# Differential-attention scores: low-half query matmuls of the two latent key chunks reworked as 64-row tiles, with the key hi/lo layout adjusted to match

A Trainium2 kernel in Tile, reviewed for correctness before it was run.

## The reference

~~~python
import math
import jax
import jax.numpy as jnp
from jax import lax
import numpy as np
D_MODEL = 1024
BATCH = 1
SEQ = 1024
DEPTH = 2
CTX_LEN = 256
GRID_W = 64
EPS = 1e-6
ROPE_BASE = 10000.0
CHUNK = 128
Q_BLOCK = 128
D_MIX = 2 * D_MODEL
ATT_QK_DIM = 64
ATT_V_DIM = 2 * ATT_QK_DIM
ATT_WIDTH = D_MODEL // 2
ATT_HEADS = ATT_WIDTH // ATT_V_DIM
SSD_HEAD_DIM = 64
SSD_WIDTH = D_MODEL
SSD_HEADS = SSD_WIDTH // SSD_HEAD_DIM
SSD_GROUPS = 2
SSD_HPG = SSD_HEADS // SSD_GROUPS
SSD_STATE = 128
SSD_CONV = 3
SSD_CONV_DIM = SSD_WIDTH + 2 * SSD_GROUPS * SSD_STATE
RET_WIDTH = D_MODEL // 2
RET_HEADS = 4
RET_V_DIM = RET_WIDTH // RET_HEADS
RET_QK_DIM = RET_V_DIM // 2
RET_DECAY_EXP_FWD = (5.0, 6.0, 7.0, 8.0)
RET_DECAY_EXP_BWD = (5.5, 6.5, 7.5, 8.5)
IN_SPLITS = (ATT_HEADS * 2 * ATT_QK_DIM, ATT_HEADS * 2 * ATT_QK_DIM, ATT_WIDTH, ATT_WIDTH,
             SSD_CONV_DIM, 2 * SSD_HEADS, SSD_WIDTH,
             RET_HEADS * RET_QK_DIM, RET_HEADS * RET_QK_DIM, RET_WIDTH, RET_WIDTH)
D_IN_PROJ = sum(IN_SPLITS)
kernel_name = 'hybrid_diffusion_parallel_heads'
def rms_norm(x, gain=None):
    xf = x.astype(jnp.float32)
    y = xf * lax.rsqrt(jnp.mean(xf * xf, axis=-1, keepdims=True) + EPS)
    if gain is not None:
        y = y * gain.astype(jnp.float32)
    return y.astype(x.dtype)
def split_columns(t, sizes):
    parts, off = [], 0
    for s in sizes:
        parts.append(t[..., off:off + s])
        off += s
    return parts
def axial_rope_table(n_rows, dim):
    row = jnp.repeat(jnp.arange(n_rows, dtype=jnp.float32), GRID_W)
    col = jnp.tile(jnp.arange(GRID_W, dtype=jnp.float32), n_rows)
    n_freq = dim // 4
    inv_freq = ROPE_BASE ** (-jnp.arange(n_freq, dtype=jnp.float32) / n_freq)
    ang = jnp.concatenate([row[:, None] * inv_freq, col[:, None] * inv_freq], axis=-1)
    return jnp.cos(ang), jnp.sin(ang)
def apply_rope(x, cos, sin):
    shape = (1, x.shape[1]) + (1,) * (x.ndim - 3) + (cos.shape[-1],)
    cs = cos.reshape(shape).astype(x.dtype)
    sn = sin.reshape(shape).astype(x.dtype)
    x1, x2 = jnp.split(x, 2, axis=-1)
    return jnp.concatenate([x1 * cs - x2 * sn, x1 * sn + x2 * cs], axis=-1)
def depthwise_centred_conv(u, w, b):
    pad = (w.shape[0] - 1) // 2
    y = lax.conv_general_dilated(u, w[:, None, :].astype(u.dtype), window_strides=(1,),
                                 padding=[(pad, pad)], dimension_numbers=('NWC', 'WIO', 'NWC'),
                                 feature_group_count=u.shape[-1])
    return jax.nn.silu(y + b.astype(u.dtype))
def diff_attention(q, k, v, lam):
    s = jnp.einsum('bqhmd,bkhmd->bhmqk', q, k).astype(jnp.float32) * (ATT_QK_DIM ** -0.5)
    p = jax.nn.softmax(s, axis=-1)
    a = p[:, :, 0] - lam * p[:, :, 1]
    return jnp.einsum('bhqk,bkhe->bqhe', a.astype(v.dtype), v)
def diff_attention_blocked(q, k, v, lam):
    b, L = q.shape[:2]
    qb = jnp.moveaxis(q.reshape((b, L // Q_BLOCK, Q_BLOCK) + q.shape[2:]), 1, 0)
    o = lax.map(lambda qq: diff_attention(qq, k, v, lam), qb)
    return jnp.moveaxis(o, 0, 1).reshape(b, L, ATT_HEADS, ATT_V_DIM)
def chunked_scan(q, k, v, log_a, s0, want_y):
    b, L, g, n = q.shape
    hg, p = v.shape[-2:]
    nc = L // CHUNK
    qc = q.reshape(b, nc, CHUNK, g, n)
    kc = k.reshape(b, nc, CHUNK, g, n)
    vc = v.reshape(b, nc, CHUNK, g, hg, p)
    cum = jnp.cumsum(log_a.astype(jnp.float32).reshape(b, nc, CHUNK, g, hg), axis=2)
    total = cum[:, :, -1]
    to_end = jnp.exp(total[:, :, None] - cum)
    chunk_states = jnp.einsum('bcjgn,bcjgh,bcjghp->bcghnp', kc, to_end, vc).astype(jnp.float32)
    def step(s, inp):
        st, tot = inp
        return jnp.exp(tot)[..., None, None] * s + st, s
    s_final, s_in = lax.scan(step, s0, (jnp.moveaxis(chunk_states, 1, 0), jnp.moveaxis(total, 1, 0)))
    if not want_y:
        return None, s_final
    s_in = jnp.moveaxis(s_in, 0, 1)
    lower = jnp.tril(jnp.ones((CHUNK, CHUNK), dtype=bool))[:, :, None, None]
    seg = cum[:, :, :, None] - cum[:, :, None]
    decay = jnp.exp(jnp.where(lower, seg, -jnp.inf))
    scores = jnp.einsum('bcign,bcjgn->bcijg', qc, kc)
    y = (jnp.einsum('bcijg,bcijgh,bcjghp->bcighp', scores, decay, vc)
         + jnp.einsum('bcign,bcigh,bcghnp->bcighp', qc, jnp.exp(cum), s_in))
    return y.reshape(b, L, g, hg, p), s_final
def bidirectional_scan(q, k, v_f, v_b, la_f, la_b, s0_f, s0_b, want_y):
    y_f, s_f = chunked_scan(q, k, v_f, la_f, s0_f, want_y)
    fl = lambda a: jnp.flip(a, axis=1)
    y_b, s_b = chunked_scan(fl(q), fl(k), fl(v_b), fl(la_b), s0_b, want_y)
    y = y_f + fl(y_b) if want_y else None
    return y, s_f, s_b
def retention_log_decay(exps):
    return jnp.log1p(-jnp.exp2(-jnp.asarray(exps, dtype=jnp.float32)))
def hybrid_layer(x, ctx, c, c_ctx, w_ada, b_ada, w_in, w_out, attn_q_norm, attn_k_norm,
                 lambda_q1, lambda_k1, lambda_q2, lambda_k2, attn_subln,
                 ssd_conv_w, ssd_conv_b, ssd_dt_bias, ssd_a_log, ssd_d, ssd_norm, ret_norm,
                 lam_init, cos, sin, need_ctx):
    bsz = x.shape[0]
    shift, scale, gate = jnp.split(jax.nn.silu(c) @ w_ada + b_ada, 3, axis=-1)
    shift_c, scale_c, gate_c = jnp.split(jax.nn.silu(c_ctx) @ w_ada + b_ada, 3, axis=-1)
    h = rms_norm(x) * (1 + scale[:, None]) + shift[:, None]
    hc = rms_norm(ctx) * (1 + scale_c) + shift_c
    aq, ak, av, ag, xbc, dtr, z, rq, rk, rv, rg = split_columns(h @ w_in, IN_SPLITS)
    aq_c, ak_c, av_c, ag_c, xbc_c, dtr_c, z_c, rq_c, rk_c, rv_c, rg_c = split_columns(hc @ w_in, IN_SPLITS)
    lam = (jnp.exp(jnp.sum(lambda_q1 * lambda_k1)) - jnp.exp(jnp.sum(lambda_q2 * lambda_k2))
           + lam_init).astype(jnp.float32)
    def attn_heads(t, gain):
        return rms_norm(t.reshape(bsz, t.shape[1], ATT_HEADS, 2, ATT_QK_DIM), gain)
    def attn_out(o, g):
        o = rms_norm(o, attn_subln) * (1.0 - lam_init)
        return o.reshape(bsz, o.shape[1], ATT_WIDTH) * jax.nn.silu(g)
    k_c = attn_heads(ak_c, attn_k_norm)
    v_c = av_c.reshape(bsz, -1, ATT_HEADS, ATT_V_DIM)
    q_l = apply_rope(attn_heads(aq, attn_q_norm), cos, sin)
    k_l = apply_rope(attn_heads(ak, attn_k_norm), cos, sin)
    v_l = av.reshape(bsz, -1, ATT_HEADS, ATT_V_DIM)
    attn_lat = attn_out(diff_attention_blocked(q_l, jnp.concatenate([k_l, k_c], axis=1),
                                               jnp.concatenate([v_l, v_c], axis=1), lam), ag)
    def ssd_prep(xbc_t, dtr_t):
        u = depthwise_centred_conv(xbc_t, ssd_conv_w, ssd_conv_b)
        L = u.shape[1]
        xs, bm, cm = split_columns(u, (SSD_WIDTH, SSD_GROUPS * SSD_STATE, SSD_GROUPS * SSD_STATE))
        xs = xs.reshape(bsz, L, SSD_GROUPS, SSD_HPG, SSD_HEAD_DIM)
        bm = bm.reshape(bsz, L, SSD_GROUPS, SSD_STATE)
        cm = cm.reshape(bsz, L, SSD_GROUPS, SSD_STATE)
        dt = jax.nn.softplus(dtr_t.astype(jnp.float32).reshape(bsz, L, 2, SSD_HEADS) + ssd_dt_bias)
        la = (dt * -jnp.exp(ssd_a_log)).reshape(bsz, L, 2, SSD_GROUPS, SSD_HPG)
        dt = dt.reshape(bsz, L, 2, SSD_GROUPS, SSD_HPG)
        return (xs, bm, cm, xs * dt[:, :, 0, ..., None], xs * dt[:, :, 1, ..., None],
                la[:, :, 0], la[:, :, 1])
    def ssd_out(y, xs, z_t):
        L = y.shape[1]
        y = y + xs * ssd_d.reshape(SSD_GROUPS, SSD_HPG, 1)
        y = y.reshape(bsz, L, SSD_WIDTH) * jax.nn.silu(z_t)
        y = rms_norm(y.reshape(bsz, L, SSD_GROUPS, SSD_WIDTH // SSD_GROUPS)).reshape(bsz, L, SSD_WIDTH)
        return y * ssd_norm
    zero_s = jnp.zeros((bsz, SSD_GROUPS, SSD_HPG, SSD_STATE, SSD_HEAD_DIM), jnp.float32)
    xs_c, bm_c, cm_c, vf_c, vb_c, laf_c, lab_c = ssd_prep(xbc_c, dtr_c)
    ys_c, ssd_sf, ssd_sb = bidirectional_scan(cm_c, bm_c, vf_c, vb_c, laf_c, lab_c, zero_s, zero_s, need_ctx)
    xs_l, bm_l, cm_l, vf_l, vb_l, laf_l, lab_l = ssd_prep(xbc, dtr)
    ys_l, _, _ = bidirectional_scan(cm_l, bm_l, vf_l, vb_l, laf_l, lab_l, ssd_sf, ssd_sb, True)
    ssd_lat = ssd_out(ys_l, xs_l, z)
    ret_la_f = retention_log_decay(RET_DECAY_EXP_FWD)[:, None]
    ret_la_b = retention_log_decay(RET_DECAY_EXP_BWD)[:, None]
    def ret_prep(q_t, k_t, v_t, rope):
        L = q_t.shape[1]
        q = q_t.reshape(bsz, L, RET_HEADS, RET_QK_DIM)
        k = k_t.reshape(bsz, L, RET_HEADS, RET_QK_DIM) * (RET_QK_DIM ** -0.5)
        if rope:
            q, k = apply_rope(q, cos, sin), apply_rope(k, cos, sin)
        v = v_t.reshape(bsz, L, RET_HEADS, 1, RET_V_DIM)
        shp = (bsz, L, RET_HEADS, 1)
        return q, k, v, jnp.broadcast_to(ret_la_f, shp), jnp.broadcast_to(ret_la_b, shp)
    def ret_out(y, g):
        L = y.shape[1]
        y = rms_norm(y.reshape(bsz, L, RET_HEADS, RET_V_DIM), ret_norm).reshape(bsz, L, RET_WIDTH)
        return y * jax.nn.silu(g)
    zero_r = jnp.zeros((bsz, RET_HEADS, 1, RET_QK_DIM, RET_V_DIM), jnp.float32)
    q_rc, k_rc, v_rc, lf_rc, lb_rc = ret_prep(rq_c, rk_c, rv_c, False)
    yr_c, ret_sf, ret_sb = bidirectional_scan(q_rc, k_rc, v_rc, v_rc, lf_rc, lb_rc, zero_r, zero_r, need_ctx)
    q_rl, k_rl, v_rl, lf_rl, lb_rl = ret_prep(rq, rk, rv, True)
    yr_l, _, _ = bidirectional_scan(q_rl, k_rl, v_rl, v_rl, lf_rl, lb_rl, ret_sf, ret_sb, True)
    ret_lat = ret_out(yr_l, rg)
    mix = jnp.concatenate([attn_lat, ssd_lat, ret_lat], axis=-1).astype(x.dtype)
    x_new = x + gate[:, None] * (mix @ w_out)
    if not need_ctx:
        return x_new, None
    attn_ctx = attn_out(diff_attention(attn_heads(aq_c, attn_q_norm), k_c, v_c, lam), ag_c)
    mix_c = jnp.concatenate([attn_ctx, ssd_out(ys_c, xs_c, z_c), ret_out(yr_c, rg_c)], axis=-1).astype(ctx.dtype)
    ctx_new = ctx + gate_c * (mix_c @ w_out)
    return x_new, ctx_new
def setup_inputs(seed: int = 0) -> dict:
    key = jax.random.key(seed)
    ks = jax.random.split(key, 24)
    f32 = jnp.float32
    def nrm(k, shape, s):
        return jax.random.normal(k, shape, f32) * s
    log_lo, log_hi = math.log(1e-3), math.log(1e-1)
    dt = jnp.exp(jax.random.uniform(ks[15], (DEPTH, 2, SSD_HEADS), f32) * (log_hi - log_lo) + log_lo)
    return {
        'x': nrm(ks[0], (BATCH, SEQ, D_MODEL), 1.0),
        'c': nrm(ks[1], (BATCH, D_MODEL), 1.0),
        'ctx': nrm(ks[2], (BATCH, CTX_LEN, D_MODEL), 1.0),
        'c_ctx': nrm(ks[3], (D_MODEL,), 1.0),
        'w_ada': nrm(ks[4], (DEPTH, D_MODEL, 3 * D_MODEL), 0.5 * D_MODEL ** -0.5),
        'b_ada': nrm(ks[5], (DEPTH, 3 * D_MODEL), 0.02),
        'w_in': nrm(ks[6], (DEPTH, D_MODEL, D_IN_PROJ), D_MODEL ** -0.5),
        'w_out': nrm(ks[7], (DEPTH, D_MIX, D_MODEL), D_MIX ** -0.5),
        'attn_q_norm': 1.0 + nrm(ks[8], (DEPTH, ATT_QK_DIM), 0.02),
        'attn_k_norm': 1.0 + nrm(ks[9], (DEPTH, ATT_QK_DIM), 0.02),
        'lambda_q1': nrm(ks[10], (DEPTH, ATT_QK_DIM), 0.1),
        'lambda_k1': nrm(ks[11], (DEPTH, ATT_QK_DIM), 0.1),
        'lambda_q2': nrm(ks[12], (DEPTH, ATT_QK_DIM), 0.1),
        'lambda_k2': nrm(ks[13], (DEPTH, ATT_QK_DIM), 0.1),
        'attn_subln': 1.0 + nrm(ks[14], (DEPTH, ATT_V_DIM), 0.02),
        'ssd_conv_w': nrm(ks[16], (DEPTH, SSD_CONV, SSD_CONV_DIM), SSD_CONV ** -0.5),
        'ssd_conv_b': nrm(ks[17], (DEPTH, SSD_CONV_DIM), 0.02),
        'ssd_dt_bias': dt + jnp.log(-jnp.expm1(-dt)),
        'ssd_a_log': jnp.log(jax.random.uniform(ks[18], (DEPTH, 2, SSD_HEADS), f32, 1.0, 16.0)),
        'ssd_d': 1.0 + nrm(ks[19], (DEPTH, SSD_HEADS), 0.1),
        'ssd_norm': 1.0 + nrm(ks[20], (DEPTH, SSD_WIDTH), 0.02),
        'ret_norm': 1.0 + nrm(ks[21], (DEPTH, RET_V_DIM), 0.02),
    }
def reference(x, c, ctx, c_ctx, w_ada, b_ada, w_in, w_out, attn_q_norm, attn_k_norm,
              lambda_q1, lambda_k1, lambda_q2, lambda_k2, attn_subln,
              ssd_conv_w, ssd_conv_b, ssd_dt_bias, ssd_a_log, ssd_d, ssd_norm, ret_norm):
    n_rows = x.shape[1] // GRID_W
    cos, sin = axial_rope_table(n_rows, ATT_QK_DIM)
    for layer in range(DEPTH):
        lam_init = 0.8 - 0.6 * math.exp(-0.3 * layer)
        x, ctx = hybrid_layer(x, ctx, c, c_ctx, w_ada[layer], b_ada[layer], w_in[layer], w_out[layer],
                              attn_q_norm[layer], attn_k_norm[layer], lambda_q1[layer], lambda_k1[layer],
                              lambda_q2[layer], lambda_k2[layer], attn_subln[layer],
                              ssd_conv_w[layer], ssd_conv_b[layer], ssd_dt_bias[layer], ssd_a_log[layer],
                              ssd_d[layer], ssd_norm[layer], ret_norm[layer],
                              lam_init, cos, sin, layer < DEPTH - 1)
    return x
_drawn_inputs = setup_inputs
def setup_inputs(seed=0):
    import zlib
    import numpy as np
    out = dict(_drawn_inputs(seed))
    spreads = {}
    factors = {'attn_q_norm': 8.0,
     'attn_k_norm': 8.0,
     'lambda_q1': 8.0,
     'lambda_k1': 8.0,
     'lambda_q2': 27.196,
     'lambda_k2': 8.0,
     'attn_subln': 33.96,
     'ssd_conv_b': 7.063,
     'ssd_d': 3.272,
     'ssd_norm': 8.0,
     'ret_norm': 27.274}
    for name, (base, spread) in spreads.items():
        noise = np.random.default_rng([zlib.crc32(name.encode()), seed]).standard_normal(out[name].shape)
        drawn = base * np.exp(spread * noise) if base else spread * noise
        out[name] = jnp.asarray(drawn.astype(out[name].dtype))
    for name, factor in factors.items():
        out[name] = (out[name] * factor).astype(out[name].dtype)
    return out
~~~

## The kernel before

This version passed the check below.

Parts that the change does not touch are left out, as marked.

~~~python
import itertools
import math
from contextlib import ExitStack
import concourse.bass as bass
import concourse.tile as tile
from concourse import mybir
from concourse._compat import with_exitstack
F32 = mybir.dt.float32
F32R = mybir.dt.float32r
I32 = mybir.dt.int32
AF = mybir.ActivationFunctionType
ALU = mybir.AluOpType
AX = mybir.AxisListType
PSUM = bass.MemoryType.PSUM
DRAM = bass.MemoryType.DRAM
P = 128
DEPTH = 2
DM = 1024
LAT = 1024
TOK = 1280
NT = TOK // P
NLT = LAT // P
KT = DM // P
CHUNKS = ((0, 512), (512, 512), (1024, 256))
ORDER = (0, 2, 1)
EPS = 1e-6
N_W = 24
ROWS = dict(dt=0, al=32, qn=64, kn=128, lam=192)
N_ROWS = 448
COLS = dict(cw=0, cb=36, sn=48, dd=56, ba=64, sub=88, ret=89)
N_COLS = 90
NU = 16
NW = 8
RAW = 3
SPREAD = 1
AHEAD = 9
SHARE = ((11, 21, 44, 36, 22, 14, 44, 34, 13, 65, 52, 65, 65, 62, 88), (10, 40, 26, 24, 34, 26, 39, 26, 22, 46, 46, 59, 45, 78, 26))
LAG = 2
LATE = (1, 0, 1, 3, 2, 2, 2, 2, 1, 1, 1, 1, 3)
PJ = 1
PN = 3
# ... lines 42 to 45 left out
class Net:
    def __init__(self, tc, ctx, a, outs):
        self.tc, self.nc, self.a, self.outs = tc, tc.nc, a, outs
        ep = ctx.enter_context
        self.act_p = ep(tc.tile_pool(name="act", bufs=1))
        self.w_p = ep(tc.tile_pool(name="wgt", bufs=2))
        self.u_p = ep(tc.tile_pool(name="unit", bufs=NU))
        self.s_p = ep(tc.tile_pool(name="work", bufs=NW))
        self.c_p = ep(tc.tile_pool(name="const", bufs=1))
        self.t_p = ep(tc.tile_pool(name="tiny", bufs=2))
        self.d_p = ep(tc.tile_pool(name="dram", bufs=1, space=DRAM))
        self.ps_mm = ep(tc.tile_pool(name="ps_mm", bufs=2, space=PSUM))
        self.ps_s = ep(tc.tile_pool(name="ps_s", bufs=3, space=PSUM))
        self.ps_t = ep(tc.tile_pool(name="ps_t", bufs=2, space=PSUM))
        self.ps_o = ep(tc.tile_pool(name="ps_o", bufs=1, space=PSUM))
# ... lines 61 to 68 left out
        self.wu = []
        self.alive = False
        self.x1k = {}
    def nm(self, s):
        self.uid += 1
        return f"{s}_{self.uid}"
    def unit(self, nm, shape=(P, TOK), dt=F32):
        return self.u_p.tile(list(shape), dt, tag="u", name=self.nm(nm))
    def work(self, nm, shape=(P, 512), dt=F32):
        return self.s_p.tile(list(shape), dt, tag="w", name=self.nm(nm))
    def tiny(self, nm, n, dt=F32, bufs=2):
        return self.t_p.tile([P, n], dt, tag=nm, name=self.nm(nm), bufs=bufs)
    def const(self, nm, shape, dt=F32):
        return self.c_p.tile(list(shape), dt, tag=nm, name=nm)
    def pmm(self):
        return self.ps_mm.tile([P, 512], F32, tag="mm", name=self.nm("mm"))
    def pss(self):
        return self.ps_s.tile([P, 512], F32, tag="s", name=self.nm("s"))
    def pst(self):
        return self.ps_t.tile([P, 512], F32, tag="t", name=self.nm("t"))
    def pso(self):
        return self.ps_o.tile([P, 512], F32, tag="o", name=self.nm("o"))
# ... lines 91 to 120 left out
    def transposes(self, srcs, sink):
        i = 0
        while i < len(srcs):
            n = min(4, len(srcs) - i)
            ps = self.pst()
            for j in range(n):
                self.nc.tensor.transpose(ps[:, j * P:(j + 1) * P], srcs[i + j], self.ident)
            sink(i, n, ps)
            i += n
# ... lines 130 to 144 left out
    def layer_params(self, l):
# ... lines 146 to 148 left out
        keep = self.c_p.tile([P, 192], F32, tag="keep", name=f"keep{l}")
# ... lines 150 to 165 left out
        self.nlam = self.c_p.tile([P, 1], F32, tag="nlam", name=f"nlam{l}")
        nc.vector.tensor_tensor(out=self.nlam, in0=ex[:, 1:2], in1=ex[:, 0:1], op=ALU.subtract)
        nc.vector.tensor_scalar(out=self.nlam, in0=self.nlam, scalar1=-lam_init, scalar2=None, op0=ALU.add)
        self.gcol = self.c_p.tile([P, 2], F32, tag="gcol", name=f"gcol{l}")
        for j, f in enumerate((0.5 * (1.0 - lam_init), 0.5)):
            nc.vector.tensor_scalar(out=self.gcol[:, j:j + 1], in0=self.cc_[l][0][:, COLS["sub"] + j:COLS["sub"] + j + 1],
                                    scalar1=f, scalar2=None, op0=ALU.mult)
        self.rg = self.c_p.tile([P, 2, NT], F32, tag="rg", name=f"rg{l}")
    def layer_cols(self, l):
        nc = self.nc
        cols = self.c_p.tile([P, N_COLS], F32, tag=f"cols{l}", name=f"cols{l}")
# ... lines 177 to 192 left out
    def ada(self, l, ns):
        nc = self.nc
        cols = self.cc_[l][0]
        if l not in self.ada_t:
            self.ada_t[l] = self.c_p.tile([P, 24, 2], F32, tag=f"ada{l}", name=f"ada{l}")
        out = self.ada_t[l]
        for n in ns:
            w = self.next_w()
            ps = self.pmm()
            for k in range(KT):
                for j in range(2):
                    nc.tensor.matmul(ps[0:4, 0:256], lhsT=self.sc[:, k, :], rhs=w[j][:, k, :],
                                     start=(k == 0 and j == 0), stop=(k == KT - 1 and j == 1))
            row = self.c_p.tile([4, 256], F32, tag="adar", name=self.nm("adar"))
            self.copy(row[0:4, 0:256], ps[0:4, 0:256], "v")
            pt = self.pst()
            for j in range(2):
                nc.tensor.matmul(pt[:, 2 * j:2 * j + 2], lhsT=row[0:4, j * P:(j + 1) * P], rhs=self.pick,
                                 start=True, stop=True)
            o = out[:, 2 * n:2 * n + 2, :]
            nc.vector.scalar_tensor_tensor(
# ... lines 214 to 217 left out
    def load_w(self, src, eng="g"):
        nc = self.nc
        hi = self.w_p.tile([P, KT, 256], F32R, tag="wh", name=self.nm("wh"))
        lo = self.w_p.tile([P, KT, 256], F32R, tag="wl", name=self.nm("wl"))
        self.stage_w(src, hi, lo, 2, eng)
        return hi, lo
    def stage_w(self, src, hi, lo, m, eng="g"):
        for k in range(0, KT, m):
            if eng == "gv":
                raw = self.unit("wr", (P, m, 256))
            else:
                raw = self.w_p.tile([P, m, 512 // m], F32, tag="raw", name=self.nm("raw"), bufs=RAW)
            self.nc.sync.dma_start(out=raw, in_=src[:, k:k + m, :])
            def piece(raw=raw, k=k):
                self.split(raw, hi[:, k:k + m, :], lo[:, k:k + m, :], eng[k // m % len(eng)])
            if eng == "g" and SPREAD and self.alive:
                self.pieces.append(piece)
            else:
                piece()
    def split(self, x, hi, lo, eng):
        nc = self.nc
        nc.scalar.activation(out=hi, in_=x, func=AF.Copy)
        e = nc.gpsimd if eng == "g" else nc.vector
        e.tensor_tensor(out=lo, in0=x, in1=hi.bitcast(F32), op=ALU.subtract)
    def prefetch(self):
        if self.queue:
            self.ready.append(self.load_w(*self.queue.pop(0)))
    def next_w(self, ahead=True):
        if not self.ready:
            self.prefetch()
# ... lines 248 to 253 left out
    def mm3(self, ps, wh, wl, ah, al, w_first):
        nc = self.nc
        n = len(wh)
        for k in range(n):
            for j, (w, x) in enumerate(((wh[k], ah[k]), (wh[k], al[k]), (wl[k], ah[k]))
                                       if w_first else
                                       ((wh[k], ah[k]), (wl[k], ah[k]), (wh[k], al[k]))):
                st, sp = (k == 0 and j == 0), (k == n - 1 and j == 2)
                if w_first:
                    nc.tensor.matmul(ps, lhsT=w, rhs=x, start=st, stop=sp)
                else:
                    nc.tensor.matmul(ps, lhsT=x, rhs=w, start=st, stop=sp)
    def t_group(self, w, ft, c, m=P):
        hi, lo = w
        f = slice(ft * P, ft * P + m)
        n = CHUNKS[c][1]
        ps = self.pmm()[0:m, 0:n]
        ah, al = self.act[c]
        self.mm3(ps, [hi[:, k, f] for k in range(KT)], [lo[:, k, f] for k in range(KT)],
                 [ah[:, k, :] for k in range(KT)], [al[:, k, :] for k in range(KT)], True)
        return ps
    def dense_t(self, w, ft, cs, evac):
# ... lines 276 to 279 left out
    def dense_n(self, w, tiles, evac):
        hi, lo = w
        for i in tiles:
# ... lines 283 to 286 left out
            self.mm3(ps[:, 0:256], [hi[:, k, :] for k in range(KT)], [lo[:, k, :] for k in range(KT)],
                     [ah[:, k, o:o + P] for k in range(KT)], [al[:, k, o:o + P] for k in range(KT)], False)
            evac(i, ps[:, 0:256])
            yield 2.6
# ... lines 291 to 297 left out
    def gates(self, w, names, last):
        nc = self.nc
        gs = [self.unit("sg") for _ in names]
        for c in (0, 1) if last else (0, 1, 2):
            t0, n = CHUNKS[c]
            for ft, g in enumerate(gs):
                self.silu2(g[:, t0:t0 + n], self.t_group(w, ft, c))
                yield n * 24 / 2400
# ... lines 306 to 309 left out
    def defer(self, n, fn):
        self.later.append([n, fn])
    def pump(self):
        if self.pieces:
# ... lines 314 to 322 left out
        except StopIteration:
            self.alive = False
            return None
    def need(self, *names):
# ... lines 327 to 344 left out
    def new_act(self, c):
        n = CHUNKS[c][1]
        h = self.act_p.tile([P, KT, n], F32R, tag=f"ah{c}", name=self.nm("ah"))
        l = self.act_p.tile([P, KT, n], F32R, tag=f"al{c}", name=self.nm("al"))
# ... lines 349 to 358 left out
    def row_bcast(self, r, n):
        ps = self.pss()
        for i in range(n // P):
            self.nc.tensor.matmul(ps[:, i * P:(i + 1) * P], lhsT=r[:, i:i + 1].to_broadcast([P, P]),
                                  rhs=self.ident, start=True, stop=True)
        return ps
    def norm_r(self, c, acc):
        n = CHUNKS[c][1]
        ps = self.pst()
        for i in range(n // P):
            self.nc.tensor.matmul(ps[:, i:i + 1], lhsT=acc[:, i * P:(i + 1) * P], rhs=self.ones,
                                  start=True, stop=True)
        return self.mean_rsqrt(ps[:, 0:n // P], n // P, DM)
    def norm_h(self, l, c, xs, r):
# ... lines 373 to 378 left out
        for k in range(KT):
# ... lines 380 to 384 left out
            if c and k % 2:
                nc.scalar.activation(out=u[:, 0:n], in_=u[:, 0:n], func=AF.Identity, bias=sh)
                self.split(u[:, 0:n], h[:, k, :], lo[:, k, :], "g")
                yield
                continue
# ... lines 390 to 393 left out
    def load_x(self, c, src, nm):
# ... lines 395 to 398 left out
        for i in range(0, len(ks), m):
            t = self.unit(nm, (P, m, n))
            for j, k in enumerate(ks[i:i + m]):
                self.nc.sync.dma_start(out=t[:, j, :], in_=src[k, :, t0:t0 + n])
                xs[k] = t[:, j, :]
# ... lines 404 to 441 left out
    def load_dt(self, l):
        raw = self.work("wdr", (P, KT, 32))
        self.nc.sync.dma_start(out=raw, in_=self.a["wdt"][l])
        self.wdt = self.unit("wdt", (P, KT, 64), F32R)
        self.split(raw, self.wdt[:, :, 0:32], self.wdt[:, :, 32:64], "v")
    def first_dense(self, l, cv, last, posts, pre):
        nc = self.nc
# ... lines 449 to 462 left out
        for c in order:
            t0, n = CHUNKS[c]
            ps = self.pmm()[0:64, 0:n]
            for k in range(KT):
                for j in range(2):
                    nc.tensor.matmul(ps, lhsT=self.wdt[:, k, :], rhs=self.act[c][j][:, k, :],
                                     start=(k == 0 and j == 0), stop=(k == KT - 1 and j == 1))
            o = self.dtT[:, t0:t0 + n]
# ... lines 471 to 473 left out
            steps = self.dt_chunk(l, c, nea, c == order[-1])
            for j, (w, ft, idx) in enumerate(specs):
                if not (j == 1 and last and c == 2):
                    self.conv_evac(ts[j], idx, cv, edges[j], c, n, self.t_group(w, ft, c))
# ... lines 478 to 491 left out
    def dt_chunk(self, l, c, nea, quick):
# ... lines 493 to 495 left out
        n = m * 32
        tl = slice(i0, i0 + m)
        def flat(t):
            return t[:, tl, :].rearrange("p t h -> p (t h)")
        pt = self.pst()
        for i in range(m):
            nc.tensor.transpose(pt[:, i * 32:(i + 1) * 32], self.dtT[:, t0 + i * P:t0 + (i + 1) * P],
                                self.ident[0:32, 0:32])
        wk = self.work("dtw", (P, 4, 128))
# ... lines 505 to 540 left out
        yield
        pc = self.pss()
        pc3 = pc[:, 0:n].rearrange("p (d t h) -> p d t h", d=2, h=16)
        nc.tensor.matmul(pc3[:, 0], lhsT=self.uf, rhs=la[:, :, 0:16], start=True, stop=True)
        nc.tensor.matmul(pc3[:, 1], lhsT=self.ub, rhs=la[:, :, 16:32], start=True, stop=True)
        pt2 = self.pst()
        nc.tensor.matmul(pt2[:, 0:n], lhsT=self.ones.to_broadcast([P, P]), rhs=la.rearrange("p t h -> p (t h)"),
                         start=True, stop=True)
        for d in range(2):
            nc.vector.tensor_scalar(out=self.ncum[:, tl, 16 * d:16 * d + 16], in0=pc3[:, d], scalar1=-1.0,
# ... lines 551 to 558 left out
        for j in range(m):
            nc.tensor.transpose(pt[0:32, j * P:(j + 1) * P], self.ncum[:, i0 + j, :], self.ident)
        nc.scalar.activation(out=self.cumT[:, t0:t0 + tn], in_=pt[0:32, 0:tn], func=AF.Copy, scale=-1.0)
        cumd = self.d_p.tile([8, 2, 2, tn], F32, tag=f"cumd{l}{c}", name=f"cumd{l}{c}")
# ... lines 563 to 578 left out
    def g_prep(self, g, last):
# ... lines 580 to 582 left out
        G = self.unit("G", (P, NT, P))
        for i in range(0, ntile, 4):
            m = min(4, ntile - i)
            ps = self.pss()
            for j in range(m):
                t = slice((i + j) * P, (i + j + 1) * P)
                nc.tensor.matmul(ps[:, j * P:(j + 1) * P], lhsT=bT[:, t], rhs=cT[:, t], start=True, stop=True)
            self.copy(G[:, i:i + m, :], ps[:, 0:m * P].rearrange("p (t c) -> p t c", c=P))
            yield (i + m) / ntile
# ... lines 592 to 613 left out
    def fwd_run(self, p, run):
# ... lines 615 to 617 left out
        new = [seq[j + 1] for j in range(9) if seq[j] in run]
        st.update({c: t[:, j, :] for j, c in enumerate(new)})
        self.states(p, 0, run, seq)
    def states(self, p, d, run, seq):
# ... lines 622 to 628 left out
        nc.gpsimd.tensor_tensor(out=xw, in0=xn[:, a:a + m].rearrange("p t (h e) -> p t h e", h=2),
                                in1=self.wend[:, a:a + m, h0:h0 + 2].unsqueeze(3).to_broadcast([P, m, 2, 64]),
                                op=ALU.mult)
        ps = self.pss()
        for c in run:
            j = c - a
            nc.tensor.matmul(ps[:, j * P:(j + 1) * P], lhsT=bn[:, c, :],
                             rhs=xw[:, j].rearrange("p h e -> p (h e)"), start=True, stop=True)
        for c in run:
            nx = st[seq[seq.index(c) + 1]]
# ... lines 639 to 642 left out
            for hh in range(2):
                e = slice(64 * hh, 64 * hh + 64)
                nc.vector.scalar_tensor_tensor(out=nx[:, e], in0=st[c][:, e],
                                               scalar=self.etot[:, c, h0 + hh:h0 + hh + 1],
                                               in1=pj[:, e], op0=ALU.mult, op1=ALU.add)
    def pair_stage1(self, p, bi, last, R):
        nc = self.nc
        cT, _, G = self.grp[p // 4]
        c0 = 2 * bi
        tk = slice(c0 * P, c0 * P + 256)
        te = self.work("te", (P, 2, 2, P))
        mt = self.work("mt", (P, 2, 2, P))
# ... lines 655 to 678 left out
    def pair_stage2(self, p, bi, cols, mt, cs):
        nc = self.nc
        xT, xn, sst = self.pair[p]
        c0 = 2 * bi
        tk = slice(c0 * P, c0 * P + 256)
        first = (8, 9)
        po = self.pso()
        for c in range(2):
            ci = c0 + c
            ops = [[], []]
            for hh in range(2):
                e = slice(64 * hh, 64 * hh + 64)
                o = po[e, c * P:(c + 1) * P]
                ops[hh].append((o, xn[:, ci, e], mt[:, hh, c, :]))
                for d in range(2):
                    if ci != first[d]:
                        ops[hh].append((o, sst[d][ci][:, e], cs[:, 2 * d + hh, c * P:(c + 1) * P]))
            for j in range(len(ops[0])):
                for hh in range(2):
                    o, w, x = ops[hh][j]
                    nc.tensor.matmul(o, lhsT=w, rhs=x, start=(j == 0), stop=(j == len(ops[0]) - 1))
        nc.vector.scalar_tensor_tensor(out=xT[:, tk], in0=xT[:, tk],
                                       scalar=cols[:, COLS["dd"] + p:COLS["dd"] + p + 1],
                                       in1=po[:, 0:256], op0=ALU.mult, op1=ALU.add)
        self.ydone[p] = self.ydone.get(p, ()) + (bi,)
    def load_R(self, p, bi):
        R = self.unit("R", (P, 2, 2, 256))
# ... lines 706 to 732 left out
        for _ in extra:
            pass
    def z_dense(self, w, ft, p, last):
        nc = self.nc
        end = LAT if last else TOK
        zu = None
        for c in (0, 1) if last else (2, 0, 1):
            while not set(((0, 1), (2, 3), (4,))[c]) <= set(self.ydone.get(p, ())):
                yield -1
            t0, n = CHUNKS[c]
            zu = zu or self.unit("zu")
            self.silu2(zu[:, t0:t0 + n], self.t_group(w, ft, c))
            yield n * 24 / 2400
        self.pair_end(p, zu, end)
    def pair_end(self, p, zu, end):
        nc = self.nc
        xT = self.pair[p][0]
        nc.gpsimd.tensor_tensor(out=xT[:, 0:end], in0=xT[:, 0:end], in1=zu[:, 0:end], op=ALU.mult)
        nc.sync.dma_start(out=self.mix[4 + p, :, 0:end], in_=xT[:, 0:end])
        nc.scalar.activation(out=zu[:, 0:end], in_=xT[:, 0:end], func=AF.Square, scale=0.5)
        if p % 4 == 0:
            self.ssq = zu
        else:
            nc.gpsimd.tensor_tensor(out=self.ssq[:, 0:end], in0=self.ssq[:, 0:end], in1=zu[:, 0:end], op=ALU.add)
        del self.pair[p]
        if p % 4 == 3:
            ssq = self.ssq
            self.defer(6, lambda: self.group_end(p // 4, ssq, end // P))
    def group_end(self, g, ssq, m):
        nc = self.nc
        pt = self.pst()
        for i in range(m):
            nc.tensor.matmul(pt[:, i:i + 1], lhsT=ssq[:, i * P:(i + 1) * P], rhs=self.ones, start=True, stop=True)
        r = self.mean_rsqrt(pt[:, 0:m], m, 512)
        self.copy(self.rg[:, g, 0:m], r, "v")
    def rope(self, x):
        nc = self.nc
        for i in range(0, NLT, 4):
            t = slice(i, i + 4)
            m = self.work("rm", (P, 4, 4, 32))
            x4 = x[:, t, :].rearrange("p t (a e) -> p t a e", e=32)
            sb = self.sin[:, t].unsqueeze(2).to_broadcast([P, 4, 4, 32])
            cb = self.cos[:, t].unsqueeze(2).to_broadcast([P, 4, 4, 32])
            nc.gpsimd.tensor_tensor(out=m, in0=x4, in1=sb, op=ALU.mult)
            nc.vector.tensor_tensor(out=x4, in0=x4, in1=cb, op=ALU.mult)
            xh = x[:, t, :].rearrange("p t (a s e) -> p t a s e", s=2, e=32)
            mh = m.rearrange("p t (a s) e -> p t a s e", s=2)
            nc.vector.tensor_tensor(out=xh[:, :, :, 0], in0=xh[:, :, :, 0], in1=mh[:, :, :, 1], op=ALU.subtract)
            nc.vector.tensor_tensor(out=xh[:, :, :, 1], in0=xh[:, :, :, 1], in1=mh[:, :, :, 0], op=ALU.add)
    def qk_norm(self, x, gain, nt):
        nc = self.nc
        ss = self.tiny("qss", 2 * NT)
        for i in range(0, nt, 4):
            n = min(4, nt - i)
            sq = self.work("qsq", (P, n, P))
            nc.scalar.activation(out=sq, in_=x[:, i:i + n], func=AF.Square)
            nc.vector.tensor_reduce(out=ss[:, 2 * i:2 * i + 2 * n],
                                    in_=sq.rearrange("p t (m d) -> p (t m) d", m=2), axis=AX.X, op=ALU.add)
        r = self.mean_rsqrt(ss[:, 0:2 * nt], 2 * nt, 64)
        xv = x[:, 0:nt].rearrange("p t (m d) -> p (t m) d", m=2)
        nc.vector.tensor_tensor(out=xv, in0=xv, in1=r.unsqueeze(2).to_broadcast([P, 2 * nt, 64]), op=ALU.mult)
        nc.gpsimd.tensor_tensor(out=xv, in0=xv, in1=gain.unsqueeze(1).to_broadcast([P, 2 * nt, 64]), op=ALU.mult)
    def head_prep(self, h, last):
        nq = NLT if last else NT
        k, = self.need(f"k{h}")
        self.qk_norm(k, self.r["kn"][:, 0:64], NT)
        yield
        self.rope(k)
        yield
        kT = []
        for m in range(2):
            t = self.unit("kT", (P, TOK), F32R)
            for i in range(0, NT, 4):
                n = min(4, NT - i)
                hl = self.work("khl", (P, n, 2, 64), F32R)
                self.split(k[:, i:i + n, 64 * m:64 * m + 64], hl[:, :, 0, :], hl[:, :, 1, :], "v")
                self.transposes([hl[:, j].rearrange("p s d -> p (s d)").bitcast(F32) for j in range(n)],
                                lambda _, n, ps: self.copy(t[:, i * P:(i + n) * P], ps[:, 0:n * P]))
            kT.append(t)
            yield
        q, = self.need(f"q{h}")
        self.qk_norm(q, self.r["qn"][:, 0:64], nq)
        yield
        self.rope(q)
        self.heads[h] = (q, kT)
        yield
    def head_a(self, q, i):
        hl = self.work("qhl", (P, 2, 2, 2, 64), F32R)
        qv = q[:, i, :].rearrange("p (m d) -> p m d", m=2).unsqueeze(2).to_broadcast([P, 2, 2, 64])
        self.split(qv, hl[:, 0], hl[:, 1], "v")
        qT = self.work("qT", (P, 4, P), F32R)
        srcs = [hl[:, s, m].rearrange("p u d -> p (u d)").bitcast(F32) for m in range(2) for s in range(2)]
        self.transposes(srcs, lambda _, n, ps: self.copy(qT, ps.rearrange("p (a t) -> p a t", a=4)))
        return qT
    def head_b(self, qT, kT, m, z, chunks):
        nc = self.nc
        pss = []
        mx = self.tiny("mx", 3)
        for ci, (t0, n) in enumerate(chunks):
            ps = self.pss()
            for s in range(2):
                nc.tensor.matmul(ps[:, 0:n], lhsT=qT[:, 2 * m + s, :], rhs=kT[m][:, t0:t0 + n],
                                 start=(s == 0), stop=(s == 1))
            nc.vector.tensor_reduce(out=mx[:, ci:ci + 1], in_=ps[:, 0:n], axis=AX.X, op=ALU.max,
                                    negate=len(chunks) == 1)
            pss.append(ps)
        if len(chunks) > 1:
            nb = self.tiny("nb", 1)
            nc.vector.tensor_reduce(out=nb, in_=mx[:, 0:3], axis=AX.X, op=ALU.max, negate=True)
        else:
            nb = mx[:, 0:1]
        em = self.unit("e")
        for ci, (t0, n) in enumerate(chunks):
            nc.scalar.activation(out=em[:, t0:t0 + n], in_=pss[ci][:, 0:n], func=AF.Exp, bias=nb,
                                 accum_out=z[:, 3 * m + ci:3 * m + ci + 1])
        return em
    def head_c1(self, e, z, chunks):
        nc = self.nc
        zv = z.rearrange("p (m c) -> p m c", m=2)
        if len(chunks) > 1:
            zs = self.tiny("zs", 2)
            nc.vector.tensor_reduce(out=zs, in_=zv, axis=AX.X, op=ALU.add)
        else:
            zs = zv[:, :, 0]
        rz = self.tiny("rz", 2)
        nc.vector.reciprocal(out=rz, in_=zs)
        rho = self.tiny("rho", 1)
        nc.vector.scalar_tensor_tensor(out=rho, in0=zs[:, 0:1], scalar=self.nlam, in1=rz[:, 1:2],
                                       op0=ALU.mult, op1=ALU.mult)
        k0 = chunks[0][0]
        nc.vector.scalar_tensor_tensor(out=e[0][:, k0:TOK], in0=e[1][:, k0:TOK], scalar=rho,
                                       in1=e[0][:, k0:TOK], op0=ALU.mult, op1=ALU.add)
        return rz
    def head_c2(self, e0, chunks):
        aT = {}
        b0 = chunks[0][0] // P
        def sink(j, n, ps):
            t = self.work("aT")
            self.copy(t[:, 0:n * P], ps[:, 0:n * P])
            aT.update({b0 + j + i: t[:, i * P:(i + 1) * P] for i in range(n)})
        self.transposes([e0[:, j * P:(j + 1) * P] for j in range(b0, NT)], sink)
        return aT
    def head_c3(self, i, aT, v, rz, O, ssq, chunks):
        nc = self.nc
        b0 = chunks[0][0] // P
        po = self.pso()
        for j in range(b0, NT):
            nc.tensor.matmul(po[:, 0:P], lhsT=aT[j], rhs=v[:, j, :], start=(j == b0), stop=(j == NT - 1))
        nc.vector.tensor_scalar(out=O[:, i, :], in0=po[:, 0:P], scalar1=rz[:, 0:1], scalar2=None, op0=ALU.mult)
        self.square_sum(O[:, i, :], ssq[:, i:i + 1])
    def square_sum(self, x, acc):
        junk = self.s_p.tile([P, P], mybir.dt.bfloat16, tag="jk", name=self.nm("junk"), bufs=1)
        self.nc.scalar.activation(out=junk, in_=x, func=AF.Square, accum_out=acc)
    def head_loop(self, h, last, extra):
        post = self.post
        nq = NLT if last else NT
        q, kT = self.heads.pop(h)
        v, = self.need(f"v{h}")
        extra = iter(extra)
        O = self.unit("O", (P, NT, P))
        ssq = self.tiny("ossq", NT)
        qTs = {0: self.head_a(q, 0), 1: self.head_a(q, 1)}
        ch = [CHUNKS if i < NLT else CHUNKS[2:] for i in range(nq)]
        st = {}
        for i in range(nq + 1):
            j = i - 1
            if i < nq:
                z = self.t_p.tile([P, 6], F32, tag="z", name=self.nm("z"), bufs=3)
                e0 = self.head_b(qTs[i], kT, 0, z, ch[i])
            if j >= 0:
                e, zj = st.pop(j)
                rz = self.head_c1(e, zj, ch[j])
            yield (i + 0.25) / (nq + 1)
            if j >= 0:
                aT = self.head_c2(e[0], ch[j])
            if i + 2 < nq:
                qTs[i + 2] = self.head_a(q, i + 2)
            yield (i + 0.5) / (nq + 1)
            if i < nq:
                e1 = self.head_b(qTs.pop(i), kT, 1, z, ch[i])
                st[i] = ((e0, e1), z)
            yield (i + 0.75) / (nq + 1)
# ... lines 915 to 924 left out
    def finish_head(self, O, ssq, gate, n, dst, kind):
# ... lines 926 to 933 left out
        for i in range(0, n, 4):
            m = min(4, n - i)
            t = slice(i * P, (i + m) * P)
            def sink(_, m, ps):
                nc.vector.scalar_tensor_tensor(out=g[:, t], in0=ps[:, 0:m * P], scalar=self.gcol[:, kind:kind + 1],
# ... lines 939 to 943 left out
    def ret_mix(self, pr, last):
# ... lines 945 to 950 left out
        self.rope(q)
        kT = self.unit("rkT")
        next(self.post, None)
        self.transposes([k[:, i, :] for i in range(nq)],
                        lambda i, n, ps: self.copy(kT[:, i * P:(i + n) * P], ps[:, 0:n * P]))
        next(self.post, None)
        yield 0.05
        qT = self.unit("rqT")
        self.transposes([q[:, i, :] for i in range(nq)],
                        lambda i, n, ps: self.copy(qT[:, i * P:(i + n) * P], ps[:, 0:n * P]))
        next(self.post, None)
        yield 0.1
        order = ([8, 9, 0, 1, 2, 3, 4, 5, 6, 7], [9, 8, 7, 6, 5, 4, 3, 2, 1, 0])
        for hh in range(2):
            h = 2 * pr + hh
            base = 0.1 + 0.45 * hh
            v, = self.need(f"rv{h}")
            d = slice(64 * hh, 64 * hh + 64)
            s = self.unit("rs", (P, NT, P))
            for f in range(2):
                nc.gpsimd.memset(s[64 * f:64 * f + 64, order[f][0], :], 0.0)
            stp = {}
            for b in range(0, NT, 4):
                m = min(4, NT - b)
                ks = self.work("ks", (P, m, 2, 64))
                for f in range(2):
                    nc.gpsimd.tensor_tensor(out=ks[:, :, f, :], in0=k[:, b:b + m, d],
                                            in1=self.retc[:, 2 + f, h:h + 1].unsqueeze(2).to_broadcast([P, m, 64]),
                                            op=ALU.mult)
                ps = self.pss()
                for j in range(m):
                    nc.tensor.matmul(ps[:, j * P:(j + 1) * P], lhsT=ks[:, j].rearrange("p f d -> p (f d)"),
                                     rhs=v[:, b + j, :], start=True, stop=True)
                st = self.work("rst", (P, 512))
                self.copy(st[:, 0:m * P], ps[:, 0:m * P], "a")
                for j in range(m):
                    stp[b + j] = st[:, j * P:(j + 1) * P]
            for j in range(NT - 1):
                for f in range(2):
                    pp = slice(64 * f, 64 * f + 64)
                    c, nx = order[f][j], order[f][j + 1]
                    nc.vector.scalar_tensor_tensor(out=s[pp, nx, :], in0=s[pp, c, :],
# ... lines 993 to 996 left out
            O = self.unit("rO", (P, NT, P))
            ssq = self.tiny("ossq", NT)
            for b in range(0, nq, 4):
                m = min(4, nq - b)
                qs = self.work("qs", (P, m, 2, 64))
                for f in range(2):
                    nc.gpsimd.tensor_tensor(out=qs[:, :, f, :], in0=q[:, b:b + m, d],
                                            in1=self.retc[:, f, h:h + 1].unsqueeze(2).to_broadcast([P, m, 64]),
                                            op=ALU.mult)
                ps = self.pss()
                for j in range(m):
                    t = slice((b + j) * P, (b + j + 1) * P)
                    nc.tensor.matmul(ps[:, j * P:(j + 1) * P], lhsT=kT[d, t], rhs=qT[d, t],
                                     start=True, stop=True)
                w = self.work("rw", (P, 4, P))
                nc.vector.tensor_tensor(out=w[:, 0:m], in0=ps[:, 0:m * P].rearrange("p (c i) -> p c i", i=P),
# ... lines 1013 to 1017 left out
                for j in range(m):
                    o = po[:, j * P:(j + 1) * P]
                    nc.tensor.matmul(o, lhsT=w[:, j, :], rhs=v[:, b + j, :], start=True, stop=False)
                    nc.tensor.matmul(o, lhsT=qt[:, j, :], rhs=s[:, b + j, :], start=False, stop=True)
                self.copy(O[:, b:b + m, :], po[:, 0:m * P].rearrange("p (c e) -> p c e", e=P))
                for j in range(m):
# ... lines 1024 to 1027 left out
    def load_mix(self, c, tiles, cols, scaled):
# ... lines 1029 to 1031 left out
        rb = None
        for k, mt in enumerate(tiles):
            raw = self.work("mr")
            nc.sync.dma_start(out=raw[:, 0:n], in_=self.mix[mt, :, t0:t0 + n])
            if scaled:
                if k % 4 == 0:
                    rb = self.row_bcast(self.rg[:, k // 4, t0 // P:(t0 + n) // P], n)
                nc.vector.scalar_tensor_tensor(out=raw[:, 0:n], in0=raw[:, 0:n],
                                               scalar=cols[:, COLS["sn"] + k:COLS["sn"] + k + 1],
                                               in1=rb[:, 0:n], op0=ALU.mult, op1=ALU.mult)
            self.split(raw[:, 0:n], h[:, k, :], lo[:, k, :], "v" if k % 2 else "g")
    def out1(self, l, last, cols, xin):
        nc = self.nc
        cs = (0, 1) if last else (0, 1, 2)
        for c in cs:
            self.load_mix(c, range(4, 12), cols, True)
            yield 0.5
        ada = self.ada_t[l]
        for ci in range(4):
            def evac(ft, t0, n, ps):
                f = 2 * ci + ft
                x = self.keep_x(f, t0, n) if self.mixed else self.work("xr")[:, 0:n]
                nc.sync.dma_start(out=x, in_=xin[f, :, t0:t0 + n])
# ... lines 1055 to 1059 left out
            for c in cs:
                t0, n = CHUNKS[c]
                for ft in range(2):
                    if self.mixed and ci > 1 and len(self.wu) < 2:
                        self.stage_u(l)
                    evac(ft, t0, n, self.t_group(w, ft, c))
# ... lines 1066 to 1073 left out
    def stage_u(self, l):
        hi = self.unit("wuh", (P, KT, P), F32R)
        lo = self.unit("wul", (P, KT, P), F32R)
        self.stage_w(self.a["wo2b"][l, len(self.wu)], hi, lo, 4)
        self.wu.append((hi, lo))
    def out2(self, l, last, cols, xout):
        nc = self.nc
# ... lines 1081 to 1084 left out
        ws = []
        for ci in range(2):
            hi, lo = self.next_w(ci == 0)
            for ft in range(2):
                f = slice(ft * P, ft * P + P)
                ws.append(([hi[:, k, f] for k in range(KT)], [lo[:, k, f] for k in range(KT)]))
        for pc in range(4):
            if len(self.wu) <= pc:
                self.stage_u(l)
        for hi, lo in self.wu:
            ws.append(([hi[:, k, :] for k in range(KT)], [lo[:, k, :] for k in range(KT)]))
        self.wu = []
        self.x1t = {}
        xs = {}
        for c in cs:
            self.load_mix(c, (0, 1, 2, 3, 12, 13, 14, 15), cols, False)
            if not last:
                xs[c] = self.load_x(c, self.x1, "xn2")
        for c in cs:
# ... lines 1104 to 1108 left out
            for f in range(KT):
                ps = self.pmm()
                self.mm3(ps[:, 0:n], ws[f][0], ws[f][1], [ah[:, k, :] for k in range(KT)],
                         [al[:, k, :] for k in range(KT)], True)
                if last:
                    x = self.x1k.pop((t0, f), None)
# ... lines 1115 to 1134 left out
    def w_order(self, l):
# ... lines 1136 to 1138 left out
        for i in range(N_W):
            q.append((wi[l, i], "gv" if i < 2 else "g"))
            if l == 0 and 10 <= i < N_W - 1:
                q += itertools.islice(late, LATE[i - 10])
# ... lines 1143 to 1145 left out
    def dense_all(self, l, last, cols, cv, xin):
# ... lines 1147 to 1167 left out
        nq = NLT if last else NT
        yield from self.two_units(self.next_w(False), "k0", "v0", NT)
        yield from self.z_dense(wz, 1, 7, last)
        self.prefetch()
# ... lines 1172 to 1193 left out
    def layer(self, l):
        last = l == DEPTH - 1
        cols, cv = self.cc_[l]
        self.mix = self.d_p.tile([16, P, TOK], F32, tag=f"mix{l}", name=f"mix{l}")
        self.x1 = self.d_p.tile([KT, P, TOK], F32, tag=f"x1_{l}", name=f"x1_{l}")
        xin = self.a["xt"] if l == 0 else self.xl
        self.have, self.ydone, self.grp, self.pair, self.heads = {}, {}, {}, {}, {}
        self.mixed = False
        self.x1t = {}
        def chain(*gs):
            for i, g in enumerate(gs):
                for f in g:
                    yield (i + (f if f is not None else 0.5)) / len(gs)
        self.first_dense(l, cv, last, self.posts, self.pre)
        self.stream = self.dense_all(l, last, cols, cv, xin)
        self.alive = True
        self.phase(chain(self.dt_rest, self.bc_prep(0, last), self.pair_prep(0),
                         self.g_prep(0, last)), 26)
# ... lines 1212 to 1230 left out
        drain(self.post)
        self.mixed = True
        while self.alive or self.later:
            self.pump()
        xout = self.outs
        if not last:
            self.xl = xout = self.d_p.tile([KT, P, TOK], F32, tag="xl", name="xl")
# ... lines 1238 to 1243 left out
    def run(self):
# ... lines 1245 to 1250 left out
        h0 = None
        for j, n in enumerate(ADA0):
            drain(self.ada(0, (n,)))
            if j == 0:
# ... lines 1255 to 1279 left out
def _layout(inp):
# ... lines 1281 to 1289 left out
    B, C, X, Z = 3072, 3328, 2048, 3616
# ... lines 1291 to 1336 left out
def kernel(**inputs):
# ... lines 1338 to 1341 left out
    from concourse.bass_utils import run_bass_kernel_spmd as _run
    nc = _bacc.Bacc("TRN2", target_bir_lowering=False, num_devices=1, dynamic_dma_scratch_size=1024)
    arrays, args = {}, {}
    for name, a in _layout(inputs).items():
        arrays[f"in_{name}_dram"] = a
        args[name] = nc.dram_tensor(f"in_{name}_dram", a.shape, _mybir.dt.from_np(a.dtype),
                                    kind="ExternalInput").ap()
    out = nc.dram_tensor("out_0_dram", (KT, P, LAT), _mybir.dt.float32, kind="ExternalOutput").ap()
    with _tile.TileContext(nc, schedule_with_timeline_sim=True) as tc:
        kernel_body(tc, args, out)
    r = _run(nc, [arrays], core_ids=[0])
# ... lines 1353 to 1355 left out
~~~

## The change

The attention scores are formed from hi/lo float32r splits of q and k. For the two 512-key chunks the change drops the lo·lo term, so the low query half needs only 64 contraction rows against the high half of k. To let the two 64-row matmuls run side by side in the PE array, keys 512–1023 store their high half in partitions 64–127, and each matmul goes to its own PSUM bank. The 256-key context chunk keeps the two full matmuls.

~~~diff
--- before.py
+++ after.py
@@ -804,9 +804,10 @@
             t = self.unit("kT", (P, TOK), F32R)
             for i in range(0, NT, 4):
                 n = min(4, NT - i)
                 hl = self.work("khl", (P, n, 2, 64), F32R)
-                self.split(k[:, i:i + n, 64 * m:64 * m + 64], hl[:, :, 0, :], hl[:, :, 1, :], "v")
+                z = int(i == 4)
+                self.split(k[:, i:i + n, 64 * m:64 * m + 64], hl[:, :, z, :], hl[:, :, 1 - z, :], "v")
                 self.transposes([hl[:, j].rearrange("p s d -> p (s d)").bitcast(F32) for j in range(n)],
                                 lambda _, n, ps: self.copy(t[:, i * P:(i + n) * P], ps[:, 0:n * P]))
             kT.append(t)
             yield
@@ -825,18 +826,24 @@
         self.transposes(srcs, lambda _, n, ps: self.copy(qT, ps.rearrange("p (a t) -> p a t", a=4)))
         return qT
     def head_b(self, qT, kT, m, z, chunks):
         nc = self.nc
-        pss = []
         mx = self.tiny("mx", 3)
+        k = kT[m]
+        qh, ql = qT[:, 2 * m, :], qT[:, 2 * m + 1, :]
+        pss = [self.pss() for _ in chunks]
         for ci, (t0, n) in enumerate(chunks):
-            ps = self.pss()
-            for s in range(2):
-                nc.tensor.matmul(ps[:, 0:n], lhsT=qT[:, 2 * m + s, :], rhs=kT[m][:, t0:t0 + n],
-                                 start=(s == 0), stop=(s == 1))
+            nc.tensor.matmul(pss[ci][:, 0:n], lhsT=qh, rhs=k[:, t0:t0 + n], start=True, stop=False)
+            if n < 512:
+                nc.tensor.matmul(pss[ci][:, 0:n], lhsT=ql, rhs=k[:, t0:t0 + n], start=False, stop=True)
+            elif ci == 1:
+                for j in range(2):
+                    r = slice(64 * j, 64 * j + 64)
+                    nc.tensor.matmul(pss[j], lhsT=ql[r], rhs=k[r, 512 * j:512 * j + 512], start=False, stop=True)
+        for ci, (t0, n) in enumerate(chunks):
+            ps = pss[ci]
             nc.vector.tensor_reduce(out=mx[:, ci:ci + 1], in_=ps[:, 0:n], axis=AX.X, op=ALU.max,
                                     negate=len(chunks) == 1)
-            pss.append(ps)
         if len(chunks) > 1:
             nb = self.tiny("nb", 1)
             nc.vector.tensor_reduce(out=nb, in_=mx[:, 0:3], axis=AX.X, op=ALU.max, negate=True)
         else:
~~~

## The check

The check is the build for the chip, then a run in the instruction-level simulator with its race detector on. The run must end, and the outputs must be finite and agree with the reference within bounds. The ways it can end:

A. it passes
B. a data race: two accesses to the same memory (SBUF, PSUM or DRAM) that nothing orders, a PSUM bank conflict among them
C. a semaphore race: a wait that different increments can meet, or an increment or clear that is not ordered with a wait and can change what the wait sees
D. deadlock or hang: instructions wait on each other for ever, whether the build finds the cycle, the simulator stops, or the run times out
E. NaN or inf turns up in an output or on the way
F. wrong values: finite, but they differ from the reference by more than the check allows
G. a read of memory that was never written or still holds another tile's data, or an access out of bounds
H. the build refuses the kernel: no space, an operand or instruction that the hardware rules do not allow, or a check of the builder such as low-precision accumulation
I. the chip stops the program with an error

## The review, before the run

**Key layout.** `z = int(i == 4)` with `i` in 0, 4, 8 covers key tiles 0–3, 4–7 and 8–9. These are tokens 0–511, 512–1023 and 1024–1279, exactly `CHUNKS`. After the transpose of `"p s d -> p (s d)"`, `k_hi` is in partitions 0–63 for chunks 0 and 2 and in 64–127 for chunk 1. `k_lo` takes the other half. The split passes the same `hi` slice to ScalarE and to the subtract, so swapping the slots swaps both consistently. In the code shown, `kT` is read only in `head_b`.

**Query layout.** `head_a` broadcasts q over `u`, so `qT[:, 2*m+s]` holds the same 64 dims in both partition halves, with s=0 high and s=1 low.
- `qh` over 128 rows gives `q_hi·k_hi + q_hi·k_lo` in either key order.
- `ql[r]` with `k[r, 512*j:...]` reads rows 0–63 for j=0 and rows 64–127 for j=1. Both hold `k_hi` for those columns.
- Chunk 2, and the context queries with `CHUNKS[2:]` (`n = 256 < 512`), use the full `ql` product as before.

**Accumulation groups.** Each `pss()` tile is [128, 512] fp32, which is one 2 KiB bank.
- Bank 0: `qh` with start, then `ql[0:64]` with stop.
- Bank 1: `qh` with start, then `ql[64:128]` with stop.
- Bank 2: `qh` with start, then `ql` with stop.

The groups for banks 0 and 1 are open together but in different banks. No start clears another group's bits, since the Trainium skill's PSUM page limits that clearing to one bank. Every group has one start and one stop, in both the three-chunk and the one-chunk call.

**Concurrent row tiles.** The skill's PSUM page forbids two row tiles writing one bank and quadrant at once. Here j=0 writes `pss[0]` and j=1 writes `pss[1]`. The preceding `qh` matmul uses all rows, so the 64-row matmuls follow it in PE order. Each accumulation follows its own first write by WAW order.

**Slots.** `ps_s` has three buffers. The old code also held three tiles until the exponentials, because `nb` needs all three maxima. First writes still come in order 0, 1, 2, and no yield lies inside `head_b`. Allocating the list before the loop adds no live tile. Every `tensor_reduce` follows both writers of its tile in program order, so the RAW dependency covers the final sum.

**Names and shapes.** The `z` in `head_prep` is local, and the parameter `z` of `head_b` is untouched before `accum_out`. The transposes lambda runs at once, so its `i` and `t` are current. `ql[r]` indexes only the first dimension, as other code does. The shapes [64, 128] and [64, 512] into [128, 512] agree.

**Numerics.** Gains near 8 on both q and k make scores large: a standard deviation near 64 after the 1/8 scale. The dropped term is the product of two split residuals. With about 12 bits kept in the high half, it is around 2^-24 to 2^-26 of the score, roughly 1e-6 to 4e-6 absolute. Even an 8-bit high half would leave about 2e-4. `mm3` already drops lo·lo everywhere.

**Least trust.** The float32r matmul with 64 contraction rows starting at partition 64 is new among the code shown. `ret_mix` already builds 64-row matmuls at partitions 0 and 64 (`lhsT=kT[d, t], rhs=qT[d, t]`), but in plain fp32. The skill's PSUM page says float32r forces all column groups. The output here is 128 wide from partition 0, so a column restriction is met, and no stated rule limits its row groups. Operands and output start at matching legal tile positions. A builder refusal is the main remaining way to fail.

Chances: A 0.82, B 0.04, C 0.01, D 0.02, E 0.01, F 0.03, G 0.01, H 0.05, I 0.01.

Forecast: A

## The result

The version passed the check. It also gave the right result on a Trainium2 chip.

## An earlier try

An earlier version of this change deadlocked:

~~~text
DeadlockException: Deadlock detected!
Tile gcol1_16241 (needed by I-16242, InstTensorScalarPtr from kernel.py::171) is waiting for a slot of tag 'gcol' of pool 'const' (bufs=1); all of that tag's slots are held by gcol0_432.
Tile s_1472_9314 (needed by I-9317, InstMatmult from kernel.py::836) is waiting for a slot of tag 's' of pool 'ps_s' (bufs=3); all of that tag's slots are held by s_1460_9241, s_1461_9242, s_1462_9243.
Tile e_1464_9255 (needed by I-9256, InstActivation from kernel.py::853) is waiting for a slot of tag 'u' of pool 'unit' (bufs=16); all of that tag's slots are held by O_1177_7991, e_1437_9153, k3_1447_9182, kT_1332_8668, kT_1368_8838, kT_961_6969, kT_996_7114, kb_1331_8667, kb_960_6968, q1_764_5754, q2_1249_8256, q3_1250_8257, sg_900_6694, v1_789_6082, v2_1113_7575, v3_1448_9183.
Tile mm_1633_10061 (needed by I-10062, InstMatmult from kernel.py::263) is waiting for a slot of tag 'mm' of pool 'ps_mm' (bufs=2); all of that tag's slots are held by mm_1585_9866, mm_1606_9936.
Tile adar_1586_9883 (needed by I-9884, InstTensorCopy from kernel.py::99) is waiting for a slot of tag 'adar' of pool 'const' (bufs=1); all of that tag's slots are held by adar_1567_9804.
[cut]
~~~

From that version to this one:

~~~diff
--- before.py
+++ after.py
@@ -794,57 +794,57 @@
         nc.gpsimd.tensor_tensor(out=xv, in0=xv, in1=gain.unsqueeze(1).to_broadcast([P, 2 * nt, 64]), op=ALU.mult)
     def head_prep(self, h, last):
         nq = NLT if last else NT
         k, = self.need(f"k{h}")
         self.qk_norm(k, self.r["kn"][:, 0:64], NT)
         yield
         self.rope(k)
         yield
         kT = []
-        kb = self.unit("kb", (P, 2, 512), F32R)
         for m in range(2):
             t = self.unit("kT", (P, TOK), F32R)
             for i in range(0, NT, 4):
                 n = min(4, NT - i)
                 hl = self.work("khl", (P, n, 2, 64), F32R)
-                self.split(k[:, i:i + n, 64 * m:64 * m + 64], hl[:, :, 0, :], hl[:, :, 1, :], "v")
+                z = int(i == 4)
+                self.split(k[:, i:i + n, 64 * m:64 * m + 64], hl[:, :, z, :], hl[:, :, 1 - z, :], "v")
                 self.transposes([hl[:, j].rearrange("p s d -> p (s d)").bitcast(F32) for j in range(n)],
                                 lambda _, n, ps: self.copy(t[:, i * P:(i + n) * P], ps[:, 0:n * P]))
-            self.nc.sync.dma_start(out=kb[64:128, m, :].bitcast(F32), in_=t[0:64, 512:1024].bitcast(F32))
-            kT.append((t, kb[:, m, :]))
+            kT.append(t)
             yield
         q, = self.need(f"q{h}")
         self.qk_norm(q, self.r["qn"][:, 0:64], nq)
         yield
         self.rope(q)
         self.heads[h] = (q, kT)
         yield
     def head_a(self, q, i):
         hl = self.work("qhl", (P, 2, 2, 2, 64), F32R)
         qv = q[:, i, :].rearrange("p (m d) -> p m d", m=2).unsqueeze(2).to_broadcast([P, 2, 2, 64])
         self.split(qv, hl[:, 0], hl[:, 1], "v")
         qT = self.work("qT", (P, 4, P), F32R)
         srcs = [hl[:, s, m].rearrange("p u d -> p (u d)").bitcast(F32) for m in range(2) for s in range(2)]
         self.transposes(srcs, lambda _, n, ps: self.copy(qT, ps.rearrange("p (a t) -> p a t", a=4)))
         return qT
     def head_b(self, qT, kT, m, z, chunks):
         nc = self.nc
         mx = self.tiny("mx", 3)
-        k, kb = kT[m]
+        k = kT[m]
         qh, ql = qT[:, 2 * m, :], qT[:, 2 * m + 1, :]
         pss = [self.pss() for _ in chunks]
         for ci, (t0, n) in enumerate(chunks):
             nc.tensor.matmul(pss[ci][:, 0:n], lhsT=qh, rhs=k[:, t0:t0 + n], start=True, stop=False)
             if n < 512:
                 nc.tensor.matmul(pss[ci][:, 0:n], lhsT=ql, rhs=k[:, t0:t0 + n], start=False, stop=True)
             elif ci == 1:
-                nc.tensor.matmul(pss[0], lhsT=ql[0:64], rhs=k[0:64, 0:512], start=False, stop=True)
-                nc.tensor.matmul(pss[1], lhsT=ql[64:128], rhs=kb[64:128], start=False, stop=True)
+                for j in range(2):
+                    r = slice(64 * j, 64 * j + 64)
+                    nc.tensor.matmul(pss[j], lhsT=ql[r], rhs=k[r, 512 * j:512 * j + 512], start=False, stop=True)
         for ci, (t0, n) in enumerate(chunks):
             ps = pss[ci]
             nc.vector.tensor_reduce(out=mx[:, ci:ci + 1], in_=ps[:, 0:n], axis=AX.X, op=ALU.max,
                                     negate=len(chunks) == 1)
         if len(chunks) > 1:
             nb = self.tiny("nb", 1)
             nc.vector.tensor_reduce(out=nb, in_=mx[:, 0:3], axis=AX.X, op=ALU.max, negate=True)
         else:
             nb = mx[:, 0:1]
~~~

## Which parts matter

Each of these was run through the same check:

- the change without its part at lines 808 to 808 (from `self.split(k[:, i:i + n, 64 * m:64 * m + 64], hl[:, :, 0, :], hl[:, :,`) of the kernel before: passed the check
- the change without its part at lines 829 to 838 (from `pss = []`) of the kernel before: passed the check

## Why

**Key and query halves agree.** `z = int(i == 4)` swaps the split slots only for key tiles 4–7, tokens 512–1023. After the transpose, k_hi is in partitions 0–63 for tokens 0–511 and in 64–127 for tokens 512–1023. `ql[r]` against `k[r, 512 * j:512 * j + 512]` therefore multiplies q_lo by k_hi for both values of j. The `qh` matmul spans all 128 rows. `head_a` puts the same 64 query dims in both halves, so `qh` does not depend on the order of k_hi and k_lo.

The runs with a part left out bear on this:
- With the old `head_b` and the new key layout, the check passes. Full-height products give the same sum in either order, so this fits.
- With the old split line and the new `head_b`, the check also passes. By the code, j=1 then forms q_lo·k_lo and loses q_lo·k_hi for 512 keys. The check therefore does not see the loss of that term, and passing it does not prove that the swap is right. That rests on the index arithmetic above. Why the loss is invisible is not settled: the residual may be too small for the bounds, or the simulator's float32r copy may leave little residual.

**Accumulation.** Each `pss()` tile is 512 fp32 wide, one bank. Banks 0 and 1 each get one `start=True` from `qh` and one `stop=True` from the 64-row matmul. The group in bank 0 is still open when the one in bank 1 starts, but they lie in different banks, so neither start clears the other's bits. Writing both 64-row matmuls to `pss[0]` would put two row tiles into one bank; marking the second one `start=True` would overwrite the `qh` sum (neither was run).

**Readers.** The loop with `tensor_reduce` comes after all matmuls in the code, and Tile orders each read behind the writers of its tile. Had the reduce stayed in the matmul loop, chunk 0's maximum would have been taken before its q_lo term arrived (not run).

**Slots.** Here the earlier try decides. It kept k_hi for tokens 512–1023 in an extra tile, `kb = self.unit("kb", (P, 2, 512), F32R)`, one slot of tag `u` per prepared head. The build stopped with all 16 `u` slots held, among them kb_960 and kb_1331. Both were created earlier in the code than the waiter e_1464, as the rising name numbers show. The tile kb of a head is read by `head_b` on every latent trip of that head's loop, so it stays held until the last of them. At least one of the two belongs to a head whose remaining work follows the waiter.

The three held score tiles, s_1460 to s_1462, come just before e_1464 in name order. That is the order of one `head_b` call: mx, three scores, nb, e. Their exponentials write e_1464, so they could not be released, and the later s_1472 waited on them. The waits on mm, adar and gcol1 come later by their name and instruction numbers; the cut message does not spell out every link.

This version gets k_hi into partitions 64–127 through the slot order of the split. It needs no extra tile and no DMA, so its `u` demand is that of the version before, which passed. The score tiles are still named up front, as in the try. Naming them takes no slot, because a slot is taken at the first write, and three were held until the exponentials before too.

**Not settled.** No run separated the extra tile from its DMA; the run with the old split line has the rest of the try without the tile, its DMA and the read of it, and it passed. The tag table and the fix together make it the likely cause.

## On a chip

The version also gave the right result on a Trainium2 chip, so the build and that run accept float32r matmuls with 64 contraction rows at partitions 0 and 64. Nothing shown says whether the check would see two row tiles meet in one bank; the code sends these two to `pss[0]` and `pss[1]`, which are different banks. Nothing shown says that the runs with a part left out were made on a chip.

## The review in hindsight

The forecast of a pass was right. It rested on the match of `z = int(i == 4)` with the 512-key chunk boundary, the separate banks for the two row tiles, and the slot count: "Allocating the list before the loop adds no live tile." By the run with the old split line, the first was not needed for the pass, though the q_lo·k_hi term for tokens 512–1023 depends on it. The earlier try failed over slots, and this version adds no tile to any tag.

The slot paragraph covered only `ps_s`. It did not say that tag `u` also gains no tile, although the earlier try put its extra tile in that pool of 16 and all 16 slots were held when it deadlocked. The diff shows it at once: it contains no new `self.unit` or `self.work` call.

The numerics bounded only the intended loss, lo·lo. They did not ask how large q_lo·k_hi is, the term lost if the halves were mismatched. The review could not know the bounds, but an estimate could have raised the question of how much a pass says about the layout. Wrong values, given 0.03, did not occur.

## What to carry to other kernels

When a hi/lo pair is rearranged across partitions, prove by index that each partial matmul meets the intended half, because the check may not see a missing correction term: here it passed even with the key split left in its old order. When operands must sit in another partition range, prefer writing them there in the first place over a copy into a new tile. In a pool that is already full, one more long-lived tile per stage can deadlock the build, so count every tag that the change touches, not only the PSUM ones.
